# A change to a kernel

A Trainium2 kernel in raw Bass. Each change is traced through the code before it is run; then its result is given, and at the end why.

## The inputs

From the reference program:

~~~python
D_MODEL = 1024
BATCH = 1
SEQ = 1024
DEPTH = 2
N_A_LAYERS = (DEPTH + 1) // 2
N_B_LAYERS = DEPTH // 2
DEEPNORM_ALPHA = (2.0 * DEPTH) ** 0.25
DEEPNORM_BETA = (8.0 * DEPTH) ** -0.25
LN_EPS = 1e-5
RMS_EPS = 1e-5
GLA_HEADS = 4
GLA_DK_TOTAL = D_MODEL // 2
GLA_DV_TOTAL = D_MODEL
GLA_DK = GLA_DK_TOTAL // GLA_HEADS
GLA_DV = GLA_DV_TOTAL // GLA_HEADS
GLA_GATE_RANK = 16
GLA_GATE_TAU = 16.0
GLA_CHUNK = 64
GLA_IN = 2 * GLA_DK_TOTAL + 2 * GLA_DV_TOTAL + GLA_GATE_RANK
SWA_GROUPS = ((128, 1), (512, 4), (2048, 16))
SWA_N_GROUPS = len(SWA_GROUPS)
SWA_HEAD_DIM = 128
SWA_Q_HEADS = 8
SWA_KV_HEADS = 2
SWA_REP = SWA_Q_HEADS // SWA_KV_HEADS
SWA_OUT = SWA_Q_HEADS * SWA_HEAD_DIM
SWA_Q_TOTAL = SWA_N_GROUPS * SWA_OUT
SWA_IN = SWA_Q_TOTAL + SWA_OUT
SWA_KV_HALF = SWA_N_GROUPS * SWA_KV_HEADS * SWA_HEAD_DIM
SWA_KV_TOTAL = 2 * SWA_KV_HALF
SWA_BLOCK = 128
ROPE_THETA = 10000.0
N_MIXERS = 2
RMS_EPS_2 = 1e-6
Q_BLOCK = 128
MAX_POS_OFFSET = 4096
DA_HEADS = 8
def setup_inputs(seed=0):
    out = dict(first_inputs(seed))
    for name, value in second_inputs(seed + 1).items():
        if name != "x":
            out[name + "_2"] = value
    return out
def setup_inputs(seed=0):
    import zlib
    import numpy as np
    out = dict(_drawn_inputs(seed))
    spreads = {}
    factors = {'gla_w_a2': 2.706,
     'gla_b_a2': 6.492,
     'gla_norm_g': 8.0,
     'norm_g0_2': 6.451,
     'lam_q1_2': 7.681,
     'lam_k1_2': 5.957,
     'lam_q2_2': 5.891,
     'lam_k2_2': 8.0,
     'subln_g_2': 6.041,
     'ada_b1_2': 5.0,
     'norm_g1_2': 8.0,
     'q_a_norm_g_2': 8.0,
     'kv_a_norm_g_2': 8.0,
     'final_norm_g_2': 2.965}
    for name, (base, spread) in spreads.items():
        noise = np.random.default_rng([zlib.crc32(name.encode()), seed]).standard_normal(out[name].shape)
        drawn = base * np.exp(spread * noise) if base else spread * noise
        out[name] = __import__('jax').numpy.asarray(drawn.astype(out[name].dtype))
    for name, factor in factors.items():
        out[name] = (out[name] * factor).astype(out[name].dtype)
    return out
~~~

## The kernel

This version passes the check below. Parts that the changes do not touch are left out, as marked.

~~~python
import math
from collections import namedtuple
from contextlib import ExitStack
import numpy as np
import concourse.bass as bass
from concourse import mybir
F32 = mybir.dt.float32
F32R = mybir.dt.float32r
I32 = mybir.dt.int32
ALU = mybir.AluOpType
ACT = mybir.ActivationFunctionType
AX = mybir.AxisListType
P = 128
S = 1024
D = 1024
KT = D // P
NT = S // P
HALF = 512
# ... lines 19 to 22 left out
GLA_HEADS, GLA_DK, GLA_DV, CHUNK, GLA_RANK, GLA_TAU = 4, 128, 256, 64, 16, 16.0
# ... lines 24 to 26 left out
DA_HEADS, DA_QK = 8, 64
MLA_HEADS, MLA_Q_LORA, MLA_KV_LORA, MLA_NOPE, MLA_ROPE = 8, 384, 256, 128, 64
LAMBDA_INIT = 0.8 - 0.6 * math.exp(-0.3 * 0)
SLOTS = dict(gate=2, gla=6 * GLA_HEADS, out0=8, swa=SWA_KV * (6 + 16), out1=8, da=4 * DA_HEADS, out2=8,
# ... lines 31 to 35 left out
N_SLOTS = _n
# ... lines 37 to 55 left out
def weight_stream(nc, g, block, name, per=2):
    lo, hi = FIRST[name] + 4, min(FIRST[name] + SLOTS[name] + 4, N_SLOTS)
# ... lines 58 to 78 left out
def split_slots(nc, pool, g, name):
    lo, hi = FIRST[name] + 2, min(FIRST[name] + SLOTS[name] + 2, N_SLOTS)
# ... lines 81 to 84 left out
def project_half(nc, g, dst, u, half, x_hi, x_lo, k_tiles=range(KT), first_block=0, signal=None):
    n = len(k_tiles)
    for j, k in enumerate(k_tiles):
        w_hi = g.w_hi[:, u, (first_block + j) * P:(first_block + j + 1) * P]
        w_lo = g.w_lo[:, u, (first_block + j) * P:(first_block + j + 1) * P]
        cols = slice(half * HALF, (half + 1) * HALF)
        nc.tensor.matmul(dst, w_hi, x_hi[:, k, cols], start=(j == 0), stop=False)
        nc.tensor.matmul(dst, w_hi, x_lo[:, k, cols], start=False, stop=False)
        mm = nc.tensor.matmul(dst, w_lo, x_hi[:, k, cols], start=False, stop=(j == n - 1))
    if signal is not None:
        mm.then_inc(signal, 1)
    return mm
# ... lines 97 to 101 left out
    s0 = FIRST["gate"]
# ... lines 103 to 172 left out
def gla_phase(nc, g):
    s0 = FIRST["gla"]
    N_ROWS = 48
    with ExitStack() as ctx:
        sb = lambda n, shape, dt=F32: ctx.enter_context(nc.sbuf_tensor(n, shape, dt))
        q_t, k_t, v_t = sb("gla_q", [P, S]), sb("gla_k", [P, S]), sb("gla_v_t", [P, S])
# ... lines 179 to 200 left out
        at = g.at
# ... lines 202 to 217 left out
        def _(pe):
# ... lines 219 to 236 left out
            def head(h, last):
# ... lines 238 to 452 left out
        def _(dve):
# ... lines 454 to 495 left out
            for h in range(GLA_HEADS):
# ... lines 497 to 539 left out
                last = b.rearrange("p o (n w) -> p (o n) w", w=CHUNK)
# ... lines 541 to 582 left out
def out_phase(nc, g, idx):
    s0 = FIRST[f"out{idx}"]
# ... lines 585 to 587 left out
    with ExitStack() as ctx:
        sb = lambda n, shape, dt=F32: ctx.enter_context(nc.sbuf_tensor(f"out{idx}_" + n, shape, dt))
        own_hi, own_lo = sb("w_hi", [P, KT - 2, S], F32R), sb("w_lo", [P, KT - 2, S], F32R)
        sq, tmp = sb("squares", [P, 2, HALF]), sb("scaled", [P, 2, HALF])
        acc = sb("sum", [P, 2, HALF])
        rs = sb("rstd", [P, 1 + both, HALF])
# ... lines 594 to 602 left out
        at, t = g.at, g.o_t
        residual = g.x_t if idx == 0 else g.x_res
        cols = (slice(0, HALF), slice(HALF, S))
        bank = lambda b: at[:, b * HALF:(b + 1) * HALF]
# ... lines 607 to 648 left out
        def _(pool):
            def split(slot, hi, lo):
                u = slot % 2
                pool.wait_ge(g.raw_full[u], 16 * (slot // 2 + 1))
                pool.sem_inc(g.split_begun, 1)
                nc.gpsimd.tensor_scalar(hi, g.w_raw[:, u, :], 1.0, 0.0, ALU.mult, ALU.add)
                pool.drain()
                nc.gpsimd.tensor_tensor(lo, g.w_raw[:, u, :], hi, ALU.subtract).then_inc(g.w_ready, 1)
                pool.drain()
                pool.sem_inc(g.raw_free, 1)
# ... lines 659 to 943 left out
def swa_phase(nc, g):
    s0 = FIRST["swa"]
    HEADS = SWA_HEADS // SWA_KV
    PER_KV = 6 + 4 * HEADS
    G = len(SWA_GROUPS)
    STEPS = [(gr, range(t, t + n)) for gr in range(G) for n in [4 if gr == 2 else 2] for t in range(0, NT, n)]
    N = len(STEPS)
    LAST_OF = [max(i for i in range(N) if STEPS[i][0] == gr) + 1 for gr in range(G)]
    ROPES = G + G * HEADS
    with ExitStack() as ctx:
        sb = lambda n, shape, dt=F32: ctx.enter_context(nc.sbuf_tensor(n, shape, dt))
        keys, vals, qs = sb("swa_k", [P, G, S]), sb("swa_v", [P, G, NT, P]), sb("swa_q", [P, G, S])
        swp = sb("swa_swapped", [P, 2, S])
        pb, pt = sb("swa_p", [P, N, HALF]), sb("swa_p_t", [P, 2, 4, P])
        cos, sin, band, blocks = g.swa_cos, g.swa_sin, g.swa_band, g.swa_blocks
        nm, den, fac = (sb("swa_" + n, [P, G * NT]) for n in ("neg_max", "den", "factors"))
# ... lines 960 to 969 left out
        bank = lambda b: g.at[:, b * HALF:(b + 1) * HALF]
        out = g.at[:, S:2 * S]
        cols = (slice(0, HALF), slice(HALF, S))
# ... lines 973 to 998 left out
        def _(sp):
# ... lines 1000 to 1006 left out
            def head(kv, hh, h, nxt):
# ... lines 1008 to 1034 left out
        def _(pool):
# ... lines 1036 to 1051 left out
            def head(kv, hh, h, nxt):
                z = kv * PER_KV + 9
                nz = hh * G + (kv * (G + ROPES) + 9)
                split_slot(nc, pool, g, s0 + z + 2, hh * 4)
                if nxt:
                    for j in range(G):
                        if j == 1:
                            pool.wait_ge(m.total_ready, h + 1)
                        split_slot(nc, pool, g, s0 + z + 3 + j, hh * 4)
                        if j == 1:
                            pool.wait_ge(m.p_ready, h * N + N)
                        rope(nxt, j, nz + j)
            sequence(pool, alone, head)
        @block.tensor
        def _(pe):
# ... lines 1067 to 1108 left out
            def head(kv, hh, h, nxt):
# ... lines 1110 to 1119 left out
                def scores(i):
                    gr, ts = STEPS[i]
                    d = SWA_STRIDE[gr]
                    if ts[0] == 0:
                        pe.wait_ge(m.rope_ready, hh * G + (kv * ROPES + G + gr + 1))
                    pe.wait_ge(m.sm_done, h * N + (i + 1))
                    w = HALF // len(ts)
                    for j, t in enumerate(ts):
                        q = residue_tile(qs[:, gr, :], d, t)
                        if t == 0 and w == 2 * P:
                            nc.tensor.matmul(bank(i % 2)[:, 0:P], q, keys[:, gr, 0:P], start=True, stop=True)
                            mm = nc.tensor.matmul(bank(i % 2)[:, P:2 * P], q, keys[:, gr, 0:P], start=True, stop=True)
                        else:
                            mm = nc.tensor.matmul(bank(i % 2)[:, j * w:(j + 1) * w], q, keys[:, gr, (t + 1) * P - w:(t + 1) * P],
                                                  start=True, stop=True)
                    mm.then_inc(m.s_done, 1)
                def turn_p(i):
                    pe.wait_ge(m.p_ready, h * N + (i + 1))
                    pe.wait_ge(m.pt_evac, h * N + (i + 1))
                    for j, (t, kt, col) in enumerate(parts(i)):
                        mm = nc.tensor.transpose(turn(i % 2)[:, j * P:(j + 1) * P], pb[:, i, col:col + P], g.ident[:, :])
                    mm.then_inc(m.t_done, 1)
# ... lines 1142 to 1180 left out
        def _(act):
# ... lines 1182 to 1215 left out
            def head(kv, hh, h, nxt):
# ... lines 1217 to 1273 left out
        def _(dve):
# ... lines 1275 to 1293 left out
            def head(kv, hh, h, nxt):
# ... lines 1295 to 1377 left out
def da_phase(nc, g):
    s0 = FIRST["da"]
    SCALE = DA_QK ** -0.5
    L, HEADS = 4, DA_HEADS
    with ExitStack() as ctx:
        sb = lambda n, shape, dt=F32: ctx.enter_context(nc.sbuf_tensor("da_" + n, shape, dt))
        own = (slice(0, DA_QK), slice(DA_QK, P))
        cols = (slice(0, HALF), slice(HALF, S))
        q_hi, q_lo, k_hi, k_lo = (sb(n, [P, 2, S], F32R) for n in ("q_hi", "q_lo", "k_hi", "k_lo"))
        v = sb("v", [P, 2, NT, P])
        raw, swp = sb("raw", [P, 2, S]), sb("swapped", [P, 2, S])
        p, p1, pt = sb("p", [P, 2, S]), sb("p_second", [P, S]), sb("p_t", [P, NT, P])
        o, rs = sb("o", [P, HALF]), sb("o_rstd", [P, HALF])
        lam_in, prod, dots = sb("lambda_vectors", [P, 4, DA_QK]), sb("lambda_products", [P, 2, DA_QK]), sb("lambda_dots", [P, 2])
        nm, den, rd = sb("neg_max", [P, 4]), sb("den", [P, 4]), sb("rden", [P, 4])
        v_t = swp[:, 0, :]
# ... lines 1394 to 1398 left out
        bank = lambda c, half: g.at[:, c * S + half * HALF:c * S + (half + 1) * HALF]
# ... lines 1400 to 1404 left out
        def heads(engine, head):
            head(0, 0, True, False)
            with engine.Fori(0, (HEADS - 2) // 2) as i:
                head(i * 2 + 1, 1, False, False)
                head(i * 2 + 2, 0, False, False)
            head(HEADS - 1, 1, False, True)
# ... lines 1411 to 1451 left out
        def _(pe):
# ... lines 1453 to 1477 left out
            def scores(h, u, n):
                if n == 0:
                    pe.wait_ge(m.lo_ready, h * 2 + 4)
                pe.wait_ge(m.exps, h * (2 * NT) + (2 * n + 1))
                tile = slice(n * P, (n + 1) * P)
                for half in range(2):
                    for c in range(2):
                        nc.tensor.matmul(bank(c, half), q_hi[own[c], u, tile], k_hi[own[c], u, cols[half]], start=True, stop=False)
                    for c in range(2):
                        nc.tensor.matmul(bank(c, half), q_lo[own[c], u, tile], k_hi[own[c], u, cols[half]], start=False, stop=False)
                    for c in range(2):
                        mm = nc.tensor.matmul(bank(c, half), q_hi[own[c], u, tile], k_lo[own[c], u, cols[half]], start=False, stop=True)
                mm.then_inc(m.s_done, 1)
            def turn_p(h, n, j):
                if j == 0:
                    pe.wait_ge(m.p_ready, h * NT + (n + 1))
                pe.wait_ge(m.t_evac, h * (2 * NT) + (2 * n + j + 1))
                for t in range(4 * j, 4 * j + 4):
                    mm = nc.tensor.transpose(turn_bank[:, (t % 4) * P:(t % 4 + 1) * P], p[:, n % 2, t * P:(t + 1) * P], g.ident[:, :])
                mm.then_inc(m.t_done, 1)
            def output(h, u, n):
                pe.wait_ge(m.t_evac, h * (2 * NT) + (2 * n + 3))
                if n == 0:
                    pe.wait_ge(m.v_ready, h * 2 + 2)
                if n % 4 == 0:
                    pe.wait_ge(m.o_evac, h * 2 + (n // 4 + 1))
                for t in range(NT):
                    mm = nc.tensor.matmul(out_bank[:, (n % 4) * P:(n % 4 + 1) * P], v[:, u, t, :], pt[:, t, :],
                                          start=(t == 0), stop=(t == NT - 1))
                mm.then_inc(m.pv_done, 1)
# ... lines 1508 to 1510 left out
            def head(h, u, first, last):
# ... lines 1512 to 1550 left out
        def _(act):
# ... lines 1552 to 1556 left out
            nc.scalar.activation(dots[:, :], dots[:, :], ACT.Exp).then_inc(m.exp_ready, 1)
            def take(hh, e):
# ... lines 1559 to 1561 left out
                else:
                    act.wait_ge(g.slot_done, hh * L + (s0 + l + 1))
                if l < 2:
                    if half == 0:
                        act.wait_ge(m.lo_ready, hh * 2 + (l + 1))
                    nc.scalar.copy(raw[:, l, cols[half]], proj(half)).then_inc(m.j_act, 1)
                elif l == 2:
                    if half == 0:
                        act.wait_ge(m.rope_ready, hh * 2 + 1)
                    nc.scalar.copy(v_t[:, cols[half]], proj(half)).then_inc(m.j_act, 1)
                else:
                    nc.scalar.activation(g.o_t[:, bass.ds(hh, 1), cols[half]], proj(half), ACT.Tanh, scale=0.5).then_inc(m.th_ready, 1)
            def high(hh, u, l):
                act.wait_ge(m.rope_ready, hh * 2 + (l + 1))
                dst, scale = ((q_hi, SCALE), (k_hi, 1.0))[l]
                nc.scalar.activation(dst[:, u, :], raw[:, l, :], ACT.Copy, scale=scale).then_inc(m.hi_ready, 1)
            def take_values(hh, u, j):
                act.wait_ge(m.vt_done, hh * 2 + (j + 1))
                nc.scalar.copy(v[:, u, 4 * j:4 * j + 4, :].rearrange("p t d -> p (t d)"), turn_bank).then_inc(m.v_ready, 1)
            def take_p(h, n, j):
                act.wait_ge(m.t_done, h * (2 * NT) + (2 * n + j + 1))
                if j == 0:
                    act.wait_ge(m.pv_done, h * NT + (n + 1))
                nc.scalar.copy(pt[:, 4 * j:4 * j + 4, :].rearrange("p t d -> p (t d)"), turn_bank).then_inc(m.t_evac, 1)
            def exp(h, n, c):
                col = 2 * (n % 2) + c
                act.wait_ge(m.nm_ready, h * (2 * NT) + (2 * n + c + 1))
                nc.scalar.activation(p1[:, :] if c else p[:, n % 2, :], map_banks(c), ACT.Exp, bias=nm[:, col:col + 1],
                                     accum_out=den[:, col:col + 1]).then_inc(m.exps, 1)
            def take_o(h, half, first):
                act.wait_ge(m.pv_done, h * NT + (4 * half + 5))
                if not (first and half == 0):
                    act.wait_ge(m.final, h * 2 + half)
                nc.scalar.activation(rs[:, :], out_bank, ACT.Square).then_inc(m.sq_ready, 1)
                nc.scalar.copy(o[:, :], out_bank).then_inc(m.o_evac, 1)
            def rstd(h, half):
                act.wait_ge(m.ss_done, h * 2 + (half + 1))
                nc.scalar.activation(rs[:, :], turn_bank, ACT.Ln, scale=1.0 / P, bias=vec(g, "eps2")).then_inc(m.ss_taken, 1)
                act.drain()
                nc.scalar.activation(rs[:, :], rs[:, :], ACT.Exp, scale=-0.5).then_inc(m.rs_ready, 1)
            def head(h, u, first, last):
                for n in range(NT):
                    if n == 0:
                        take(h, 7)
                    elif not last:
                        take(h + 1, n - 1)
                    if n == 1 and not first:
                        rstd(h - 1, 1)
                    if n == 4:
                        rstd(h, 0)
                    if n in (6, 7) and not last:
                        take_values(h + 1, 1 - u, n - 6)
                    nxt = (h, n + 1) if n < NT - 1 else None if last else (h + 1, 0)
                    take_p(h, n, 0)
                    if nxt:
                        exp(*nxt, 0)
                    take_p(h, n, 1)
                    if nxt:
                        exp(*nxt, 1)
                    if n in (4, 5) and not last:
                        high(h + 1, 1 - u, n - 4)
                    if n == 3:
                        take_o(h, 0, first)
                    if n == NT - 1:
                        take_o(h, 1, first)
# ... lines 1627 to 1640 left out
        def _(dve):
            dve.sem_inc(m.j_dve, 2)
            dve.sem_inc(m.lo_ready, 2)
# ... lines 1644 to 1649 left out
            nc.vector.tensor_tensor(g.neg_lambda[:, :], dots[:, 1:2], dots[:, 0:1], ALU.subtract)
            dve.drain()
            nc.vector.tensor_scalar(g.neg_lambda[:, :], g.neg_lambda[:, :], LAMBDA_INIT, None, ALU.subtract)
            nc.vector.tensor_scalar(g.subln[:, :], vec(g, "subln"), 1.0 - LAMBDA_INIT, None, ALU.mult)
            dve.drain()
            def low(hh, u, l):
                dve.wait_ge(m.hi_ready, hh * 2 + (l + 1))
                dst, hi, scale = ((q_lo, q_hi, SCALE), (k_lo, k_hi, 1.0))[l]
                nc.vector.scalar_tensor_tensor(out=dst[:, u, :], in0=raw[:, l, :], scalar=scale, in1=hi[:, u, :], op0=ALU.mult, op1=ALU.subtract)\
                    .then_inc(m.lo_ready, 1)
            def gate(hh, half):
                dve.wait_ge(m.th_ready, hh * 2 + (half + 1))
                nc.vector.scalar_tensor_tensor(out=o_half(hh, half), in0=o_half(hh, half), scalar=1.0, in1=proj(half), op0=ALU.add, op1=ALU.mult)\
                    .then_inc(m.j_dve, 1)
            def negative_max(h, n, c):
                col = 2 * (n % 2) + c
                if c == 0:
                    dve.wait_ge(m.s_done, h * NT + (n + 1))
                nc.vector.tensor_reduce(nm[:, col:col + 1], map_banks(c), AX.X, ALU.max, negate=True).then_inc(m.nm_ready, 1)
            def combine(h, n):
                b = n % 2
                dve.wait_ge(m.exps, h * (2 * NT) + (2 * n + 3))
                nc.vector.reciprocal(rd[:, 2 * b:2 * b + 2], den[:, 2 * b:2 * b + 2])
                dve.drain()
                nc.vector.tensor_tensor(rd[:, 2 * b + 1:2 * b + 2], rd[:, 2 * b + 1:2 * b + 2], g.neg_lambda[:, :], ALU.mult)
                nc.vector.tensor_scalar(p[:, b, :], p[:, b, :], rd[:, 2 * b:2 * b + 1], None, ALU.mult)
                dve.drain()
                nc.vector.scalar_tensor_tensor(out=p[:, b, :], in0=p1[:, :], scalar=rd[:, 2 * b + 1:2 * b + 2],
                                               in1=p[:, b, :], op0=ALU.mult, op1=ALU.add).then_inc(m.p_ready, 1)
            def final(h, half):
                dve.wait_ge(m.rs_ready, h * 2 + (half + 1))
                nc.vector.scalar_tensor_tensor(out=o[:, :], in0=o[:, :], scalar=g.subln[:, :], in1=rs[:, :], op0=ALU.mult, op1=ALU.mult)
                dve.drain()
                nc.vector.tensor_tensor(o_half(h, half), o_half(h, half), o[:, :], ALU.mult).then_inc(m.final, 1)
            def head(h, u, first, last):
                for n in range(NT):
                    if n == 0:
                        gate(h, 1)
                    if n == NT - 1 and not last:
                        gate(h + 1, 0)
                    nxt = (h, n + 1) if n < NT - 1 else None if last else (h + 1, 0)
                    if nxt:
                        negative_max(*nxt, 0)
                        negative_max(*nxt, 1)
                    if n in (5, 6) and not last:
                        low(h + 1, 1 - u, n - 5)
                    if n == 2 and not first:
                        final(h - 1, 1)
                    if n == 5:
                        final(h, 0)
                    if nxt:
                        combine(*nxt)
            low(0, 0, 0)
            low(0, 0, 1)
            gate(0, 0)
            negative_max(0, 0, 0)
            negative_max(0, 0, 1)
            combine(0, 0)
            heads(dve, head)
            final(HEADS - 1, 1)
            dve.drain()
def mla_in_phase(nc, g):
    s0 = FIRST["mla_in"]
    N_Q, N_KV = MLA_Q_LORA // P, MLA_KV_LORA // P
# ... lines 1714 to 1722 stand in the diff
        @block.sync
        def _(sp):
            weight_stream(nc, g, block, "mla_in")(sp)
        @block.gpsimd
        def _(pool):
            with pool.Fori(0, 3) as i:
                for u in range(2):
                    split_slot(nc, pool, g, s0 + 2 + u, i * 2)
            pool.wait_ge(m.swapped, 1)
            nc.gpsimd.tensor_tensor(swp[:, :], swp[:, :], g.sin[:, :], ALU.mult).then_inc(m.turned, 1)
            with pool.Fori(0, 4) as i:
                for u in range(2):
                    split_slot(nc, pool, g, s0 + 8 + u, i * 2)
        @block.tensor
        def _(pe):
            def square_sums(l):
                base = 0 if l < N_Q else S
                pe.wait_ge(m.evac, l + 1)
                for half in range(2):
                    c = slice(half * HALF, (half + 1) * HALF)
                    mm = nc.tensor.matmul(at[:, base + half * HALF:base + (half + 1) * HALF], g.ones[:, :], sq[:, l % 2, c],
                                          start=l in (0, N_Q), stop=l in (N_Q - 1, N_L - 1))
                mm.then_inc(m.ss_done, 1)
            for l in range(1, N_L + 1):
                pe.wait_ge(g.w_ready, s0 + l + 1)
                if l >= 2:
                    pe.wait_ge(m.evac, l - 1)
                for half in range(2):
                    project_half(nc, g, g.pj[:, l % 2, half * HALF:(half + 1) * HALF], l % 2, half, g.x_hi, g.x_lo,
# ... lines 1752 to 1759 stand in the diff
                    pe.wait_ge(m.gate_done, i * 2 + (u + 1))
                    for half in range(2):
                        project_half(nc, g, g.pj[:, u, half * HALF:(half + 1) * HALF], u, half, g.x_hi, g.x_lo,
                                     signal=g.slot_done if half else None)
        @block.scalar
        def _(act):
            def rstd(j, n):
                act.wait_ge(m.ss_done, (N_Q, N_L)[j])
                nc.scalar.activation(rs[:, j, :], at[:, j * S:(j + 1) * S], ACT.Ln, scale=1.0 / (n * P), bias=vec(g, "eps2"))
                act.drain()
                nc.scalar.activation(rs[:, j, :], rs[:, j, :], ACT.Exp, scale=-0.5).then_inc(m.rs_ready, 1)
            for l in range(N_L):
                act.wait_ge(g.slot_done, s0 + l + 1)
                nc.scalar.copy(raw[:, l, :], g.pj[:, l % 2, :])
                if l >= 2:
                    act.wait_ge(m.ss_done, l - 1)
                nc.scalar.activation(sq[:, l % 2, :], g.pj[:, l % 2, :], ACT.Square).then_inc(m.evac, 1)
            act.wait_ge(g.slot_done, s0 + N_L + 1)
            swap_halves(nc, swp[:, :], g.pj[:, N_L % 2, :]).then_inc(m.swapped, 1)
            rstd(0, N_Q)
# ... lines 1780 to 1798 stand in the diff
            for l in range(N_L):
                if l in (0, N_Q):
                    dve.wait_ge(m.rs_ready, 1 if l == 0 else 2)
                gain = vec(g, "q_a_norm", l) if l < N_Q else vec(g, "kv_a_norm", l - N_Q)
                nc.vector.scalar_tensor_tensor(out=raw[:, l, :], in0=raw[:, l, :], scalar=gain, in1=rs[:, int(l >= N_Q), :],
# ... lines 1804 to 1818 stand in the diff
    N_Q, N_KV = MLA_Q_LORA // P, MLA_KV_LORA // P
# ... lines 1820 to 1839 stand in the diff
        @block.gpsimd
        def _(pool):
            for j in range(PAIRS):
                if j % 2 == 0:
                    split_slot(nc, pool, g, s0 + 2 + j // 2, 0)
                pool.wait_ge(m.swapped, j + 1)
                nc.gpsimd.tensor_tensor(swp[:, j % 2, :], swp[:, j % 2, :], g.sin[:, :], ALU.mult).then_inc(m.turned, 1)
            with pool.Fori(0, PAIRS) as i:
                for u in range(2):
# ... lines 1849 to 1993 stand in the diff
        @block.sync
        def _(sp):
            for u in range(2):
                sp.wait_ge(g.raw_full[u], 16 * (last // 2))
def build(nc, d, stop=None):
    g = Program(d)
    ctx = ExitStack()
    with ctx:
        sb = lambda n, shape, dt=F32: ctx.enter_context(nc.sbuf_tensor(n, shape, dt))
        sem = lambda n: ctx.enter_context(nc.semaphore(n))
        g.x_hi, g.x_lo = sb("x_hi", [P, KT, S], F32R), sb("x_lo", [P, KT, S], F32R)
        g.w_hi, g.w_lo = sb("w_hi", [P, 2, S], F32R), sb("w_lo", [P, 2, S], F32R)
        g.w_raw = sb("w_raw", [P, 2, S])
        g.o_t = sb("o_t", [P, KT, S])
        g.vecs, g.ident, g.ones = sb("vecs", [P, N_VECS]), sb("ident", [P, P]), sb("ones", [P, P])
        g.mod = sb("modulation", [P, 48])
        g.pj = ctx.enter_context(nc.psum_tensor("pj", [P, 2, S], F32))
        g.at = ctx.enter_context(nc.psum_tensor("at", [P, 2 * S], F32))
        g.raw_full = [sem("raw_full0"), sem("raw_full1")]
        g.raw_free, g.split_begun, g.w_ready, g.slot_done = (sem(n) for n in ("raw_free", "split_begun", "w_ready", "slot_done"))
# ... lines 2014 to 2017 left out
        with ExitStack() as gla:
            g.b = gla.enter_context(nc.sbuf_tensor("gate_cumsum", [P, GLA_HEADS, S], F32))
            g.level_mask = gla.enter_context(nc.sbuf_tensor("level_mask", [P, len(LEVELS) + 1, P], F32))
# ... lines 2021 to 2026 left out
        with ExitStack() as swa:
            own = lambda n, width: swa.enter_context(nc.sbuf_tensor(n, [P, width], F32))
            g.swa_cos, g.swa_sin, g.swa_band, g.swa_blocks = own("swa_cos", S), own("swa_sin", S), own("swa_band", 6 * P), own("swa_blocks", P)
# ... lines 2030 to 2035 left out
        g.cos, g.sin = sb("rope_cos", [P, S]), sb("rope_sin", [P, S])
        out_phase(nc, g, 1)
        if stop == "out1":
            return drain_stream(nc, g, "out1")
        nc.clear_and_free_semaphores(sorted(set(free) - set(nc.free_semaphores)))
        nc.all_engine_barrier()
        g.neg_lambda, g.subln = sb("neg_lambda", [P, 1]), sb("subln_scaled", [P, 1])
        da_phase(nc, g)
        if stop == "da":
            return drain_stream(nc, g, "da")
        out_phase(nc, g, 2)
# ... lines 2047 to 2054 stand in the diff
def slots_of(w):
    c = w.shape[1]
    return w.reshape(KT, P, c // P, P).transpose(2, 1, 0, 3).reshape(c // P, P, KT * P)
def layout(inputs):
    a = {n: np.asarray(v) for n, v in inputs.items()}
    f = np.float32
    slots = np.zeros((N_SLOTS, P, D), f)
    w = a["gla_w_in"][0]
    hk, hv = GLA_HEADS * GLA_DK, GLA_HEADS * GLA_DV
    gate = np.zeros((D, P), f)
    gate[:, :GLA_RANK] = w[:, 2 * hk + 2 * hv:]
    slots[0] = slots_of(gate)[0]
    slots[1, :GLA_RANK, :hk] = a["gla_w_a2"][0]
    q, k, v, z = (slots_of(w[:, i:j]) for i, j in ((0, hk), (hk, 2 * hk), (2 * hk, 2 * hk + hv), (2 * hk + hv, 2 * hk + 2 * hv)))
    at = FIRST["gla"]
# ... lines 2070 to 2076 left out
    at = FIRST["swa"]
# ... lines 2078 to 2089 left out
    w, n_l, at = a["w_in1_2"], MLA_Q_LORA + MLA_KV_LORA, FIRST["mla_in"]
    k_pe = w[:, n_l:n_l + MLA_ROPE]
    slots[at:at + 14] = np.concatenate([slots_of(w[:, :n_l]), slots_of(np.concatenate([k_pe, k_pe], 1)), slots_of(w[:, n_l + MLA_ROPE:])])
    w_q = a["w_q_b_2"].reshape(3, P, MLA_HEADS, MLA_NOPE + MLA_ROPE)
    w_kv = a["w_kv_b_2"].reshape(2, P, MLA_HEADS, 2, P)
    at = FIRST["mla"]
# ... lines 2096 to 2098 left out
    for h in range(MLA_HEADS):
# ... lines 2100 to 2102 left out
    half = P // 2
    inv = (f(10000.0) ** (-(np.arange(half, dtype=f) * f(2.0)) / f(P))).astype(f)
    ang = (np.arange(S, dtype=f)[None, :] * inv[:, None]).astype(f)
    cos, sin = np.cos(ang).astype(f), np.sin(ang).astype(f)
# ... lines 2107 to 2158 left out
~~~

## The check

Each version is built for the chip and then run in the instruction-level simulator with its race detector on. The run must end, and the outputs must be finite and agree with the reference within bounds. A version can fail by a data race, a semaphore race, a deadlock, NaN or inf, wrong values, a read of memory that it has not written, or a refusal by the build. The simulator fills memory that was never written with NaN and refuses most reads of bytes that still belong to an earlier tile.

## Change 1, to the kernel above

~~~diff
--- before.py
+++ after.py
@@ -1714,9 +1714,10 @@
     N_L = N_Q + N_KV
     with ExitStack() as ctx:
         sb = lambda n, shape, dt=F32: ctx.enter_context(nc.sbuf_tensor("mla_" + n, shape, dt))
-        raw, sq, rs = sb("latents", [P, N_L, S]), sb("latent_squares", [P, 2, S]), sb("latent_rstd", [P, 2, S])
+        sq, rs = sb("latent_squares", [P, 2, S]), sb("latent_rstd", [P, 2, S])
+        raw = g.o_t[:, KT - N_L:KT, :]
         rot, swp = sb("pe_cosined", [P, S]), sb("pe_swapped", [P, S])
-        names = "evac ss_done rs_ready swapped cosined turned th_ready gate_done normed hi_ready pe_rotated pe_hi_ready".split()
+        names = "evac ss_done rs_ready swapped turned th_ready gate_done normed hi_ready pe_rotated pe_hi_ready".split()
         m = semaphores(nc, "mla_in_", names)
         block = ctx.enter_context(nc.Block())
         at = g.at
@@ -1752,8 +1753,6 @@
                                  signal=g.slot_done if half else None)
                 square_sums(l - 1)
             pe.wait_ge(m.evac, N_L)
-            pe.wait_ge(m.swapped, 1)
-            pe.wait_ge(m.cosined, 1)
             with pe.Fori(0, KT // 2) as i:
                 for u in range(2):
                     pe.wait_ge(g.w_ready, i * 2 + (s0 + N_L + 2 + u))
@@ -1780,19 +1779,19 @@
             rstd(1, N_KV)
             act.wait_ge(m.pe_rotated, 1)
             nc.scalar.copy(g.k_pe_hi[:, :], rot[:, :]).then_inc(m.pe_hi_ready, 1)
+            for l in range(N_L):
+                act.wait_ge(m.normed, l + 1)
+                nc.scalar.copy(g.lat_hi[:, l, :], raw[:, l, :]).then_inc(m.hi_ready, 1)
             with act.Fori(0, KT // 2) as i:
                 for u in range(2):
                     act.wait_ge(g.slot_done, i * 2 + (s0 + N_L + 2 + u))
                     nc.scalar.activation(g.o_t[:, bass.ds(i * 2 + u, 1), :], g.pj[:, u, :], ACT.Tanh, scale=0.5).then_inc(m.th_ready, 1)
-            act.wait_ge(m.normed, N_L)
-            for l in range(N_L):
-                nc.scalar.copy(g.x_hi[:, l, :], raw[:, l, :]).then_inc(m.hi_ready, 1)
         @block.vector
         def _(dve):
-            dve.sem_inc(m.gate_done, 2)
+            dve.sem_inc(m.gate_done, 1)
             dve.wait_ge(g.slot_done, s0 + N_L + 1)
             dve.wait_ge(m.swapped, 1)
-            nc.vector.tensor_tensor(rot[:, :], g.pj[:, N_L % 2, :], g.cos[:, :], ALU.mult).then_inc(m.cosined, 1)
+            nc.vector.tensor_tensor(rot[:, :], g.pj[:, N_L % 2, :], g.cos[:, :], ALU.mult).then_inc(m.gate_done, 1)
             dve.drain()
             dve.wait_ge(m.turned, 1)
             nc.vector.tensor_tensor(rot[:, :], rot[:, :], swp[:, :], ALU.add).then_inc(m.pe_rotated, 1)
@@ -1804,15 +1803,15 @@
                                                op0=ALU.mult, op1=ALU.mult).then_inc(m.normed, 1)
             dve.wait_ge(m.pe_hi_ready, 1)
             nc.vector.tensor_tensor(g.k_pe_lo[:, :], rot[:, :], g.k_pe_hi[:, :], ALU.subtract)
+            for l in range(N_L):
+                dve.wait_ge(m.hi_ready, l + 1)
+                nc.vector.tensor_tensor(g.lat_lo[:, l, :], raw[:, l, :], g.lat_hi[:, l, :], ALU.subtract)
             with dve.Fori(0, KT // 2) as i:
                 for u in range(2):
                     dve.wait_ge(m.th_ready, i * 2 + (u + 1))
                     o = g.o_t[:, bass.ds(i * 2 + u, 1), :].rearrange("p o s -> p (o s)")
                     nc.vector.scalar_tensor_tensor(out=o, in0=o, scalar=1.0, in1=g.pj[:, u, :], op0=ALU.add, op1=ALU.mult)\
                         .then_inc(m.gate_done, 1)
-            for l in range(N_L):
-                dve.wait_ge(m.hi_ready, l + 1)
-                nc.vector.tensor_tensor(g.x_lo[:, l, :], raw[:, l, :], g.x_hi[:, l, :], ALU.subtract)
 def mla_phase(nc, g):
     s0 = FIRST["mla"]
     SCALE = (MLA_NOPE + MLA_ROPE) ** -0.5
@@ -1820,20 +1819,27 @@
     PAIRS = MLA_HEADS // 2
     with ExitStack() as ctx:
         sb = lambda n, shape, dt=F32: ctx.enter_context(nc.sbuf_tensor("mla_" + n, shape, dt))
-        q_hi, q_lo, k_hi, k_lo = (sb(n, [P, S], F32R) for n in ("q_hi", "q_lo", "k_hi", "k_lo"))
-        v = sb("v", [P, NT, P])
-        swp, q_pe = sb("q_pe_swapped", [P, 2, S]), sb("q_pe", [P, PAIRS, S])
-        pe_both = sb("q_pe_hi_lo", [P, 2, S], F32R)
+        q_hi, q_lo, k_hi, k_lo = (g.x_hi[:, j, :] for j in range(4))
+        pe_both = g.x_lo
+        p, pt = sb("p", [P, 2, S]), sb("p_t", [P, 2, S])
+        v, v_t = sb("v", [P, NT, P]), sb("v_t", [P, S])
+        swp, q_pe = p, pt
         own = (slice(0, MLA_ROPE), slice(MLA_ROPE, P))
-        p, pt = sb("p", [P, 2, S]), sb("p_t", [P, 2, NT, P])
-        v_t = p[:, 0, :]
         mx, nm, den, rd = sb("max", [P, 2]), sb("neg_max", [P, 2]), sb("den", [P, 2]), sb("rden", [P, 2])
-        names = ("swapped cosined turned pe_ready pe_hi_ready pair_ready hi_ready lo_ready proj_done vt_done vt_copied v_ready s_done nm_ready exps p_ready "
+        names = ("swapped cosined turned pe_ready pe_hi_ready hi_ready lo_ready proj_done vt_done vt_copied v_ready s_done nm_ready exps p_ready "
                  "t_done pt_evac pv_done o_taken").split()
         m = semaphores(nc, "mla_", names)
         block = ctx.enter_context(nc.Block())
         at = g.at
+        cols = (slice(0, HALF), slice(HALF, S))
+        q_bank, k_bank, v_bank, out = at[:, 0:S], at[:, S:2 * S], g.pj[:, 0, :], g.pj[:, 1, :]
         pe_banks = (g.pj[:, 0, :], g.pj[:, 1, :], at[:, 0:S], at[:, S:2 * S])
+        def heads(engine, head):
+            with engine.Fori(0, PAIRS - 1) as i:
+                head(i, 0, False)
+                head(i, 1, False)
+            head(PAIRS - 1, 0, False)
+            head(PAIRS - 1, 1, True)
         @block.sync
         def _(sp):
             weight_stream(nc, g, block, "mla")(sp)
@@ -1849,145 +1855,188 @@
                     split_slot(nc, pool, g, s0 + 4 + u, i * 2)
         @block.tensor
         def _(pe):
+            def project(bank, u, k_tiles, first_block, signal):
+                for half in range(2):
+                    project_half(nc, g, bank[:, cols[half]], u, half, g.lat_hi, g.lat_lo, k_tiles, first_block, signal=signal if half else None)
+            def project_q(u):
+                project(q_bank, u, range(N_Q), 0, m.proj_done)
+            def project_k(u):
+                project(k_bank, u, range(N_Q, N_Q + N_KV), N_Q, m.proj_done)
+            def project_v(u):
+                project(v_bank, u, range(N_Q, N_Q + N_KV), N_Q + N_KV, g.slot_done)
             for j in range(PAIRS):
                 if j % 2 == 0:
                     pe.wait_ge(g.w_ready, s0 + j // 2 + 1)
-                for half in range(2):
-                    project_half(nc, g, pe_banks[j][:, half * HALF:(half + 1) * HALF], j // 2, half, g.x_hi, g.x_lo,
-                                 range(N_Q), N_Q * (j % 2), signal=m.proj_done if half and j % 2 == 0 else g.slot_done if half else None)
-            pe.wait_ge(m.swapped, PAIRS)
-            pe.wait_ge(m.cosined, PAIRS)
-            with pe.Fori(0, PAIRS) as i:
-                for u in range(2):
-                    h = i * 2 + u
-                    pe.wait_ge(g.w_ready, h + (s0 + 3))
-                    pe.wait_ge(m.pt_evac, h * NT + 1)
+                project(pe_banks[j], j // 2, range(N_Q), N_Q * (j % 2), g.slot_done if j % 2 else m.proj_done)
+            pe.wait_ge(g.w_ready, s0 + 3)
+            pe.wait_ge(m.swapped, 3)
+            pe.wait_ge(m.cosined, 3)
+            project_q(0)
+            pe.wait_ge(m.swapped, 4)
+            pe.wait_ge(m.cosined, 4)
+            project_k(0)
+            project_v(0)
+            def head(i, u, last):
+                h = i * 2 + u
+                def scores(n):
+                    if n == 0:
+                        pe.wait_ge(m.lo_ready, h + 1)
+                    elif n >= 2:
+                        pe.wait_ge(m.exps, h * NT + (n - 1))
+                    tile = slice(n * P, (n + 1) * P)
                     for half in range(2):
-                        project_half(nc, g, g.pj[:, 0, half * HALF:(half + 1) * HALF], u, half, g.x_hi, g.x_lo,
-                                     range(N_Q), 0, signal=m.proj_done if half else None)
-                    pe.wait_ge(m.o_taken, h + 1)
-                    for half in range(2):
-                        project_half(nc, g, g.pj[:, 1, half * HALF:(half + 1) * HALF], u, half, g.x_hi, g.x_lo,
-                                     range(N_Q, N_Q + N_KV), N_Q, signal=m.proj_done if half else None)
-                    for half in range(2):
-                        project_half(nc, g, at[:, half * HALF:(half + 1) * HALF], u, half, g.x_hi, g.x_lo,
-                                     range(N_Q, N_Q + N_KV), N_Q + N_KV, signal=g.slot_done if half else None)
+                        c = cols[half]
+                        dst = at[:, (n % 2) * S:(n % 2 + 1) * S][:, c]
+                        nc.tensor.matmul(dst, q_hi[:, tile], k_hi[:, c], start=True, stop=False)
+                        nc.tensor.matmul(dst, q_hi[:, tile], k_lo[:, c], start=False, stop=False)
+                        nc.tensor.matmul(dst, q_lo[:, tile], k_hi[:, c], start=False, stop=False)
+                        q_rot = pe_both[:, h, tile]
+                        nc.tensor.matmul(dst, q_rot, g.k_pe_hi[:, c], start=False, stop=False)
+                        mm = nc.tensor.matmul(dst, q_rot, g.k_pe_lo[:, c], start=False, stop=True)
+                    mm.then_inc(m.s_done, 1)
+                def turn_v():
                     pe.wait_ge(m.vt_copied, h + 1)
                     for t in range(NT):
-                        mm = nc.tensor.transpose(at[:, S + t * P:S + (t + 1) * P], v_t[:, t * P:(t + 1) * P], g.ident[:, :])
+                        mm = nc.tensor.transpose(v_bank[:, t * P:(t + 1) * P], v_t[:, t * P:(t + 1) * P], g.ident[:, :])
                     mm.then_inc(m.vt_done, 1)
-                    for n in range(NT + 2):
-                        if n < NT:
-                            if n == 0:
-                                pe.wait_ge(m.lo_ready, h + 1)
-                                pe.wait_ge(m.pair_ready, i + 1)
-                            elif n == 1:
-                                pe.wait_ge(m.v_ready, h + 1)
-                            else:
-                                pe.wait_ge(m.exps, h * NT + (n - 1))
-                            for half in range(2):
-                                cols = slice(half * HALF, (half + 1) * HALF)
-                                dst = at[:, (n % 2) * S + half * HALF:(n % 2) * S + (half + 1) * HALF]
-                                tile = slice(n * P, (n + 1) * P)
-                                nc.tensor.matmul(dst, q_hi[:, tile], k_hi[:, cols], start=True, stop=False)
-                                nc.tensor.matmul(dst, q_hi[:, tile], k_lo[:, cols], start=False, stop=False)
-                                nc.tensor.matmul(dst, q_lo[:, tile], k_hi[:, cols], start=False, stop=False)
-                                nc.tensor.matmul(dst, pe_both[:, u, tile], g.k_pe_hi[:, cols], start=False, stop=False)
-                                mm = nc.tensor.matmul(dst, pe_both[:, u, tile], g.k_pe_lo[:, cols], start=False, stop=True)
-                            mm.then_inc(m.s_done, 1)
-                        if n >= 2:
-                            pe.wait_ge(m.pt_evac, h * NT + n)
-                            for t in range(NT):
-                                mm = nc.tensor.matmul(g.pj[:, 1, (n - 2) * P:(n - 1) * P], v[:, t, :], pt[:, n % 2, t, :],
-                                                      start=(t == 0), stop=(t == NT - 1))
-                            mm.then_inc(m.pv_done, 1)
-                        if 1 <= n <= NT:
-                            pe.wait_ge(m.p_ready, h * NT + n)
-                            if n >= 2:
-                                pe.wait_ge(m.pt_evac, h * NT + n)
-                            for t in range(NT):
-                                mm = nc.tensor.transpose(g.pj[:, 0, t * P:(t + 1) * P], p[:, (n - 1) % 2, t * P:(t + 1) * P], g.ident[:, :])
-                            mm.then_inc(m.t_done, 1)
+                def turn_p(n):
+                    pe.wait_ge(m.p_ready, h * NT + (n + 1))
+                    if n == 0:
+                        pe.wait_ge(m.v_ready, h + 1)
+                    else:
+                        pe.wait_ge(m.pt_evac, h * NT + n)
+                    for t in range(NT):
+                        mm = nc.tensor.transpose(g.pj[:, 0, t * P:(t + 1) * P], p[:, n % 2, t * P:(t + 1) * P], g.ident[:, :])
+                    mm.then_inc(m.t_done, 1)
+                def output(n):
+                    pe.wait_ge(m.pt_evac, h * NT + (n + 1))
+                    if n == 0:
+                        pe.wait_ge(m.o_taken, h + 1)
+                    for t in range(NT):
+                        mm = nc.tensor.matmul(out[:, n * P:(n + 1) * P], v[:, t, :], pt[:, n % 2, t * P:(t + 1) * P],
+                                              start=(t == 0), stop=(t == NT - 1))
+                    mm.then_inc(m.pv_done, 1)
+                scores(0)
+                turn_v()
+                scores(1)
+                turn_p(0)
+                for n in range(2, NT):
+                    scores(n)
+                    output(n - 2)
+                    turn_p(n - 1)
+                if not last:
+                    pe.wait_ge(g.w_ready, h + (s0 + 4))
+                    pe.wait_ge(m.exps, h * NT + (NT - 1))
+                    project_q(1 - u)
+                output(NT - 2)
+                turn_p(NT - 1)
+                if not last:
+                    pe.wait_ge(m.exps, h * NT + NT)
+                    project_k(1 - u)
+                output(NT - 1)
+                if not last:
+                    project_v(1 - u)
+            for h in range(MLA_HEADS):
+                head(h // 2, h % 2, h == MLA_HEADS - 1)
         @block.scalar
         def _(act):
-            act.sem_inc(m.pt_evac, 1)
+            def split_pair(j):
+                act.wait_ge(m.pe_ready, j + 1)
+                for c in range(2):
+                    hi = nc.scalar.copy(pe_both[own[c], 2 * j + c, :], q_pe[own[c], j % 2, :])
+                hi.then_inc(m.pe_hi_ready, 1)
             for j in range(PAIRS):
                 if j % 2 == 0:
                     act.wait_ge(m.proj_done, j // 2 + 1)
                 else:
                     act.wait_ge(g.slot_done, s0 + j // 2 + 1)
                 if j >= 2:
-                    act.wait_ge(m.pe_ready, j - 1)
+                    split_pair(j - 2)
                 swap_halves(nc, swp[:, j % 2, :], pe_banks[j]).then_inc(m.swapped, 1)
-            act.wait_ge(m.pe_ready, PAIRS)
-            with act.Fori(0, PAIRS) as i:
-                for u in range(2):
-                    h = i * 2 + u
-                    if u == 0:
-                        for c in range(2):
-                            hi = nc.scalar.copy(pe_both[own[c], c, :], q_pe[own[c], bass.ds(i, 1), :].rearrange("p o s -> p (o s)"))
-                        hi.then_inc(m.pe_hi_ready, 1)
-                    act.wait_ge(m.proj_done, h * 2 + (2 + 1))
-                    nc.scalar.copy(q_hi[:, :], g.pj[:, 0, :]).then_inc(m.hi_ready, 1)
-                    act.wait_ge(m.proj_done, h * 2 + (2 + 2))
-                    nc.scalar.copy(k_hi[:, :], g.pj[:, 1, :]).then_inc(m.hi_ready, 1)
-                    act.wait_ge(g.slot_done, h + (s0 + 3))
-                    nc.scalar.copy(v_t, at[:, 0:S]).then_inc(m.vt_copied, 1)
-                    act.wait_ge(m.vt_done, h + 1)
-                    nc.scalar.copy(v[:, :, :].rearrange("p t d -> p (t d)"), at[:, S:2 * S]).then_inc(m.v_ready, 1)
-                    for n in range(NT + 1):
-                        if n < NT:
-                            b = n % 2
-                            if n >= 2:
-                                act.wait_ge(m.t_done, h * NT + (n - 1))
-                            act.wait_ge(m.nm_ready, h * NT + (n + 1))
-                            nc.scalar.activation(p[:, b, :], at[:, b * S:(b + 1) * S], ACT.Exp, bias=nm[:, b:b + 1],
-                                                 scale=SCALE, accum_out=den[:, b:b + 1]).then_inc(m.exps, 1)
-                        if n >= 1:
-                            act.wait_ge(m.t_done, h * NT + n)
-                            if n >= 3:
-                                act.wait_ge(m.pv_done, h * NT + (n - 2))
-                            nc.scalar.copy(pt[:, (n - 1) % 2, :, :].rearrange("p t d -> p (t d)"), g.pj[:, 0, :]).then_inc(m.pt_evac, 1)
+            split_pair(2)
+            split_pair(3)
+            def take_q(h):
+                act.wait_ge(m.proj_done, h * 2 + (2 + 1))
+                nc.scalar.copy(q_hi, q_bank).then_inc(m.hi_ready, 1)
+            def take_kv(h):
+                act.wait_ge(m.proj_done, h * 2 + (2 + 2))
+                nc.scalar.copy(k_hi, k_bank).then_inc(m.hi_ready, 1)
+                act.wait_ge(g.slot_done, h + (s0 + 3))
+                nc.scalar.copy(v_t[:, :], v_bank).then_inc(m.vt_copied, 1)
+            def head(i, u, last):
+                h = i * 2 + u
+                for n in range(NT + 1):
+                    if n < NT:
+                        b = n % 2
+                        if n >= 2:
+                            act.wait_ge(m.t_done, h * NT + (n - 1))
+                        act.wait_ge(m.nm_ready, h * NT + (n + 1))
+                        nc.scalar.activation(p[:, b, :], at[:, b * S:(b + 1) * S], ACT.Exp, bias=nm[:, b:b + 1],
+                                             scale=SCALE, accum_out=den[:, b:b + 1]).then_inc(m.exps, 1)
+                        if n == 0:
+                            act.wait_ge(m.vt_done, h + 1)
+                            nc.scalar.copy(v[:, :, :].rearrange("p t d -> p (t d)"), v_bank).then_inc(m.v_ready, 1)
+                    elif not last:
+                        take_q(h + 1)
+                    if n >= 1:
+                        act.wait_ge(m.t_done, h * NT + n)
+                        if n >= 3:
+                            act.wait_ge(m.pv_done, h * NT + (n - 2))
+                        nc.scalar.copy(pt[:, (n - 1) % 2, :], g.pj[:, 0, :]).then_inc(m.pt_evac, 1)
+                if not last:
+                    take_kv(h + 1)
+            take_q(0)
+            take_kv(0)
+            heads(act, head)
         @block.vector
         def _(dve):
             dve.sem_inc(m.o_taken, 1)
+            def lower_pair(j):
+                dve.wait_ge(m.pe_hi_ready, j + 1)
+                for c in range(2):
+                    nc.vector.tensor_tensor(pe_both[own[1 - c], 2 * j + c, :], q_pe[own[c], j % 2, :], pe_both[own[c], 2 * j + c, :], ALU.subtract)
+                dve.drain()
             for j in range(PAIRS):
+                if j >= 2:
+                    lower_pair(j - 2)
                 dve.wait_ge(m.swapped, j + 1)
-                nc.vector.tensor_tensor(q_pe[:, j, :], pe_banks[j], g.cos[:, :], ALU.mult).then_inc(m.cosined, 1)
+                nc.vector.tensor_tensor(q_pe[:, j % 2, :], pe_banks[j], g.cos[:, :], ALU.mult).then_inc(m.cosined, 1)
                 dve.drain()
                 dve.wait_ge(m.turned, j + 1)
-                nc.vector.tensor_tensor(q_pe[:, j, :], q_pe[:, j, :], swp[:, j % 2, :], ALU.add).then_inc(m.pe_ready, 1)
-            dve.drain()
-            with dve.Fori(0, PAIRS) as i:
-                for u in range(2):
-                    h = i * 2 + u
-                    if u == 0:
-                        dve.wait_ge(m.pe_hi_ready, i + 1)
-                        for c in range(2):
-                            lo = nc.vector.tensor_tensor(pe_both[own[1 - c], c, :], q_pe[own[c], bass.ds(i, 1), :].rearrange("p o s -> p (o s)"),
-                                                         pe_both[own[c], c, :], ALU.subtract)
-                        lo.then_inc(m.pair_ready, 1)
-                    dve.wait_ge(m.hi_ready, h * 2 + 1)
-                    nc.vector.tensor_tensor(q_lo[:, :], g.pj[:, 0, :], q_hi[:, :], ALU.subtract)
-                    dve.wait_ge(m.hi_ready, h * 2 + 2)
-                    nc.vector.tensor_tensor(k_lo[:, :], g.pj[:, 1, :], k_hi[:, :], ALU.subtract).then_inc(m.lo_ready, 1)
-                    for n in range(NT + 1):
-                        if n >= 1:
-                            b = (n - 1) % 2
-                            dve.wait_ge(m.exps, h * NT + n)
-                            nc.vector.reciprocal(rd[:, b:b + 1], den[:, b:b + 1])
-                            dve.drain()
-                            nc.vector.tensor_scalar(p[:, b, :], p[:, b, :], rd[:, b:b + 1], None, ALU.mult).then_inc(m.p_ready, 1)
-                        if n < NT:
-                            b = n % 2
-                            dve.wait_ge(m.s_done, h * NT + (n + 1))
-                            nc.vector.tensor_reduce(mx[:, b:b + 1], at[:, b * S:(b + 1) * S], AX.X, ALU.max)
-                            dve.drain()
-                            nc.vector.tensor_scalar(nm[:, b:b + 1], mx[:, b:b + 1], -SCALE, None, ALU.mult).then_inc(m.nm_ready, 1)
-                    dve.wait_ge(m.pv_done, h * NT + NT)
-                    o_h = g.o_t[:, bass.ds(h, 1), :].rearrange("p o s -> p (o s)")
-                    nc.vector.tensor_tensor(o_h, o_h, g.pj[:, 1, :], ALU.mult).then_inc(m.o_taken, 1)
-                    dve.drain()
+                nc.vector.tensor_tensor(q_pe[:, j % 2, :], q_pe[:, j % 2, :], swp[:, j % 2, :], ALU.add).then_inc(m.pe_ready, 1)
+            lower_pair(2)
+            lower_pair(3)
+            def lower_q(h):
+                dve.wait_ge(m.hi_ready, h * 2 + 1)
+                nc.vector.tensor_tensor(q_lo, q_bank, q_hi, ALU.subtract)
+            def lower_k(h):
+                dve.wait_ge(m.hi_ready, h * 2 + 2)
+                nc.vector.tensor_tensor(k_lo, k_bank, k_hi, ALU.subtract).then_inc(m.lo_ready, 1)
+            def head(i, u, last):
+                h = i * 2 + u
+                for n in range(NT + 1):
+                    if n >= 1:
+                        b = (n - 1) % 2
+                        dve.wait_ge(m.exps, h * NT + n)
+                        nc.vector.reciprocal(rd[:, b:b + 1], den[:, b:b + 1])
+                        dve.drain()
+                        nc.vector.tensor_scalar(p[:, b, :], p[:, b, :], rd[:, b:b + 1], None, ALU.mult).then_inc(m.p_ready, 1)
+                    if n < NT:
+                        b = n % 2
+                        dve.wait_ge(m.s_done, h * NT + (n + 1))
+                        nc.vector.tensor_reduce(mx[:, b:b + 1], at[:, b * S:(b + 1) * S], AX.X, ALU.max)
+                        dve.drain()
+                        nc.vector.tensor_scalar(nm[:, b:b + 1], mx[:, b:b + 1], -SCALE, None, ALU.mult).then_inc(m.nm_ready, 1)
+                if not last:
+                    lower_q(h + 1)
+                    lower_k(h + 1)
+                dve.wait_ge(m.pv_done, h * NT + NT)
+                o_h = g.o_t[:, bass.ds(h, 1), :].rearrange("p o s -> p (o s)")
+                nc.vector.tensor_tensor(o_h, o_h, out, ALU.mult).then_inc(m.o_taken, 1)
+                dve.drain()
+            lower_q(0)
+            lower_k(0)
+            heads(dve, head)
 def drain_stream(nc, g, name):
     last = min((FIRST[name] + SLOTS[name] if name else 0) + 4, N_SLOTS)
     with nc.Block() as block:
@@ -2047,8 +2096,10 @@
         if stop == "out2":
             return drain_stream(nc, g, "out2")
         g.k_pe_hi, g.k_pe_lo = sb("mla_k_pe_hi", [P, S], F32R), sb("mla_k_pe_lo", [P, S], F32R)
-        mla_in_phase(nc, g)
-        mla_phase(nc, g)
+        with ExitStack() as mla:
+            g.lat_hi, g.lat_lo = (mla.enter_context(nc.sbuf_tensor(n, [P, 5, S], F32R)) for n in ("mla_latents_hi", "mla_latents_lo"))
+            mla_in_phase(nc, g)
+            mla_phase(nc, g)
         if stop == "mla":
             return drain_stream(nc, g, "mla")
         out_phase(nc, g, 3)
~~~

### Trace

1. The diff, hunk by hunk.
- `mla_in_phase` allocations: `raw` becomes `g.o_t[:, 3:8, :]` (N_L = 5); semaphore `cosined` is removed.
- PE of `mla_in`: the waits on `swapped` and `cosined` before the gate loop are removed.
- ACT and DVE of `mla_in`: the hi/lo split moves before the gate loop and writes `g.lat_hi`, `g.lat_lo`; `gate_done` starts at 1 and the cosine multiply adds 1.
- `mla_phase` allocations: `q_hi, q_lo, k_hi, k_lo` are `g.x_hi[:, 0..3]`; `pe_both = g.x_lo`; `swp = p`, `q_pe = pt`; `v_t` is its own tensor; `pair_ready` is removed; `q_bank`, `k_bank` in `at`, `v_bank = pj[:,0]`, `out = pj[:,1]`.
- PE, ACT, DVE of `mla_phase`: rewritten, with the next head projected inside the current one.
- `build`: `lat_hi`, `lat_lo`, `[P, 5, S]` each.

2. Space. Persistent tensors: x 64 KiB, w 24, `o_t` 32, cos/sin 8, `k_pe` 8, small ones under 2: about 138 KiB. `lat` adds 40. `mla_in` adds `sq, rs, rot, swp` = 24, total about 202. `mla_phase` adds 8+8+4+4 = 24, also about 202. The Trainium skill, "SBUF — State Buffer", gives about 208 KiB usable. `N_VECS` is left out, so the exact total cannot be formed; the visible margin is about 6 KiB.

3. Removed PE waits in `mla_in`. Can the gate projection overwrite `pj[:,1]` (slot N_L = 5) while it is read? Gate u=1, i=0 waits `gate_done >= 2`. The second count comes from the cosine multiply, which follows `dve.wait_ge(m.swapped, 1)`, so both readers have finished. Gate u=0 writes `pj[:,0]`, covered by `pe.wait_ge(m.evac, N_L)`. Later values: i=0 gates bring 3 and 4; i=1 waits 3 and 4; i=3 waits 7 and 8. All increments are DVE's own, in sequence. Consistent.

4. `raw` inside `o_t`. ACT writes `raw[:, l]`, DVE normalises in place (`normed` l+1), ACT copies after `act.wait_ge(m.normed, l + 1)`, DVE subtracts after `hi_ready >= l+1`. The gate `Tanh` writes `o_t[k]`; for k ≥ 3 this is `raw[k-3]`, which the `lat_lo` subtracts read without a signal of their own. Tanh k waits `slot_done`; projection k waits `gate_done >= k+1`. For k=3 that is 4, the increment of DVE gate 1. That gate comes after all five subtracts on DVE, whose queue the Trainium skill, "PSUM — Partial Sum Buffer", calls strict FIFO, and is a writer of other bytes. Chain: subtract, gate 1, projection 3, Tanh 3. For k=7 the value is 8, later still. Tanh 0..2 touch `o_t[0..2]`, outside `raw`. The first `raw` write depends on the phase boundary after `out_phase(nc, g, 2)`, whose lines are left out.

5. No cycle in `mla_in`. ACT: `rstd`, `pe_rotated`, `k_pe_hi`, `normed` 1..5. DVE: cosine, `turned`, add, normalise on `rs_ready`, `pe_hi_ready`, `hi_ready`. Each producer precedes without needing a gate.

6. Prologue of `mla_phase`. Pair j projects into `pe_banks[j]`. ACT order: swap 0, swap 1, `split_pair(0)` (waits `pe_ready >= 1`, the add that read `swp[0]`), swap 2, `split_pair(1)`, swap 3, splits 2 and 3. DVE: before `q_pe[:, 0]` is rewritten for j=2, `lower_pair(0)` waits `pe_hi_ready >= 1` and drains. `project_q(0)` writes `at[:,0:S]` = bank of pair 2 after `swapped`, `cosined` ≥ 3; `project_k(0)` and `project_v(0)` follow ≥ 4. `proj_done` is 2 after the pairs; `take_q(0)` waits 3, `take_kv(0)` 4. `scores(0)` waits `lo_ready >= 1`, incremented after all `lower_pair` drains, so all eight `pe_both` rows are written. The first `Exp` into `p` (= `swp`) and first copy into `pt` (= `q_pe`) come after `scores(0)`, hence after every prologue read.

7. Operands of `lower_pair`. For c=1: inputs `q_pe[64:128]` and `pe_both[64:128]` start in one quadrant; the output starts at partition 0. The removed code had the same partitions, and the inputs agree as the VectorE rule asks. `q_lo`, `k_lo` take one PSUM and one SBUF input. ACT writes of F32R go to F32R tensors.

8. PSUM in the steady state, head h.
- `scores(0)`, `scores(1)` overwrite `q_bank`, `k_bank` after `lo_ready >= h+1`, which follows `lower_q`, `lower_k` and, through `hi_ready`, ACT's copies.
- `turn_v` writes `pj[:,0]` after `vt_copied`; `turn_p(0)` after `v_ready`.
- `turn_p(n)` waits `pt_evac >= 8h+n`. With the initial increment gone, copy n−1 brings exactly 8h+n. `output(n)` waits 8h+n+1, copy n.
- `project_q(1-u)` waits `exps >= 8h+7` (exp 6, last reader of bank set 0); `project_k` waits 8h+8.
- `project_v` writes `pj[:,0]` after `output(7)`, which waited `pt_evac >= 8h+8`.
- `output(0)` waits `o_taken >= h+1`; DVE's multiply reads `out` after `pv_done >= 8h+8`, when all eight outputs are complete. Each `start=True` group finishes before the next opens in that bank.

9. SBUF reuse across heads. `take_q(h+1)` overwrites `q_hi` after `proj_done` from `project_q`, issued after `scores(7)`; matmuls complete in program order per the Trainium skill, "TensorE: Matmul & The Clock Gate". The same covers `k_hi`, and `q_lo`, `k_lo` through `hi_ready`. `v_t` is rewritten after `slot_done` of `project_v`, later than `turn_v(h)`. `v` is rewritten after `vt_done >= h+2`, from a transpose after `output(7)`. Does the `pt` copy for n=1,2 of head h+1, which has no `pv_done` wait, overtake `output(6)`, `output(7)`? It waits `t_done` from `turn_p(0)` of h+1, issued after both. Exp 0 and 1 of h+1 follow `s_done`, after `turn_p(7)`; `rd` and `den` reuse passes through `p_ready` and that same transpose.

10. Cycle test at the end of a head. PE: `project_q` needs exp 6; `output(6)` needs copy 6, which ACT issues after exp 7 on `t_done` of `turn_p(6)`, already issued. ACT at n=8: `take_q(h+1)` needs `proj_done >= 2h+5`, which `project_q` gives; then copy 7 needs `turn_p(7)`, which needs `p_ready` 8h+8. DVE gives that before `lower_q(h+1)`. `lower_k` needs `take_kv`, after copy 7, needing `project_k`, which needs only exp 7. At the start: ACT exp 0 needs `scores(0)`, then `vt_done` from `turn_v`, which needs `vt_copied` from before. No cycle.

11. Weight slots. Head h uses slot s0+2+h in `w[h % 2]`; PE waits `w_ready >= s0+h+4` for head h+1, buffer `1-u`. `slot_done` reaches s0+h+4 at `project_v`, as `take_kv(h+1)` expects; h=7 projects nothing, total s0+10 as before. `split_slot` is left out; buffer `1-u` was released one head earlier. `x_hi`, `x_lo` are not read as activations in this phase; their refill before later use lies in lines left out.

12. Weighing. No fault appears in the printed lines. The riskiest new access is the gate `Tanh` over `raw` in `o_t[3:8]`, closed by `pe.wait_ge(m.gate_done, i * 2 + (u + 1))` with the DVE gate behind the subtracts. Residual risks are the SBUF margin and the unseen phase boundaries. The version is expected to pass.

Verdict before the run: it passes the check (chance of passing: 72 in 100).

### Result

The version passed the check. It also gave the right result on a Trainium2 chip.

## Why change 1 passed

A near version failed with a data race:

~~~text
RaceCondition: Single-core race (core 0)
WRITE(mla_p_t) without proper synchronization with prior op READ(mla_p_t) which is DVE instruction #1639, but this WRITE is only synchronized with DVE instructions through #1637.
Prior Instruction I-16947 : DVE TensorTensor wait:S[mla_pe_hi_ready]>=1 out=[dt.float32r@x_lo_set+524288:[[8192, 64], [1, 1024]]] in=[dt.float32@mla_p_t_set:[[2048, 64], [1, 1024]], dt.float32r@x_lo_set:[[8192, 64], [1, 1024]]] op=AluOpType.subtract 
[cut]
~~~

From that version to this one:

~~~diff
--- before.py
+++ after.py
@@ -1996,4 +1996,5 @@
                 for c in range(2):
                     nc.vector.tensor_tensor(pe_both[own[1 - c], 2 * j + c, :], q_pe[own[c], j % 2, :], pe_both[own[c], 2 * j + c, :], ALU.subtract)
+                dve.drain()
             for j in range(PAIRS):
                 if j >= 2:
~~~

The change aliases `q_pe` onto `pt` with only two rows, `q_pe[:, j % 2, :]`, so pair 2 reuses the row of pair 0. On DVE, `lower_pair(0)` reads `q_pe[own[c], 0, :]`, and the cosine multiply `nc.vector.tensor_tensor(q_pe[:, j % 2, :], pe_banks[j], g.cos[:, :], ALU.mult)` for j = 2 then rewrites that row. The only wait between them, `dve.wait_ge(m.swapped, j + 1)`, counts ACT's swaps and says nothing about DVE's reads. The `dve.drain()` that ends `lower_pair` orders them.

The near version lacks that line. Its message names a read of `mla_p_t` by I-16947, a DVE subtract waiting on `mla_pe_hi_ready>=1` and writing `x_lo`: the c = 0 subtract of `lower_pair(0)`. The writer is cut from the message; it is likely the j = 2 cosine multiply.

The rule is read from the message and the one-line repair: a write over bytes that an earlier DVE instruction reads needs a wait or drain, and queue order does not count. The Trainium skill, "VectorE: DVE Perf Modes", reports stale data only for read-after-write on one engine; no chip run of the near version is shown. Before the change `q_pe` had `PAIRS` rows, so no pair reused another pair's row.

The trace in hindsight. Step 6 decided it: it named the rewrite of `q_pe[:, 0]` for j = 2 and closed it with the `pe_hi_ready >= 1` wait and the drain in `lower_pair(0)`, the line the near version lacks. 

Step 12 ranked the gate `Tanh` over `raw` as the riskiest access and left this drain out. Step 4 closed it by DVE queue order and the increment of `gate_done`, which fires on completion of a later DVE instruction.

Steps 2, 4 and 11 rested on left-out lines: `N_VECS`, the phase boundary and `split_slot`. The pass settles the space margin and those boundaries for the checker, and the chip run gave the right result.

To carry over. When a change shrinks a per-iteration buffer to two rotating rows or aliases it onto another tensor, find each rewrite of a row and check that a drain or semaphore orders it after the last read, even when reader and writer are both on DVE.
